# A change to a kernel

A Trainium2 kernel in Tile. Each change is traced through the code before it is run; then its result is given, and at the end why.

## The inputs

From the reference program:

~~~python
D_MODEL = 1024
BATCH = 1
SEQ = 512
DEPTH = 1
D_HEAD = 64
NSA_HEADS = 8
NSA_KV_HEADS = 2
NSA_GROUP = NSA_HEADS // NSA_KV_HEADS
D_NSA = NSA_HEADS * D_HEAD
D_KV = NSA_KV_HEADS * D_HEAD
N_BRANCH = 3
N_GATES = NSA_HEADS * N_BRANCH
CMP_BLOCK = 32
CMP_STRIDE = 16
CMP_HIDDEN = 256
SEL_BLOCK = 64
SEL_TOPK = 16
WINDOW = 512
Q_BLOCK = 64
GMLP_GROUPS = 8
GMLP_GROUP_DIM = 64
D_GMLP = GMLP_GROUPS * GMLP_GROUP_DIM
CHUNK = 128
D_MIX = D_NSA + D_GMLP
D_PROJ = D_NSA + 6 * D_KV + N_GATES + 2 * D_GMLP
SPLITS = (D_NSA, D_NSA + D_KV, D_NSA + 2 * D_KV, D_NSA + 3 * D_KV, D_NSA + 4 * D_KV, D_NSA + 5 * D_KV, D_NSA + 6 * D_KV, D_NSA + 6 * D_KV + N_GATES)
REL_BUCKETS = 32
REL_MAX_DIST = 128
D_FF = 2816
CONV_WIDTH = 3
EPS = 1e-6
NEG_INF = -1e30
FORCED_SCORE = 1e4
kernel_name = "hybrid_nsa_sgu_convffn_block"
_first_inputs = setup_inputs
_narrow_inputs = setup_inputs
~~~

The reference program's inputs, by name, type and shape:

~~~text
x: float32 [1, 512, 1024]
rel_bias: float32 [32, 8]
attn_norm: float32 [1, 1024]
w_in: float32 [1, 1024, 2328]
q_norm: float32 [1, 64]
k_norm_cmp: float32 [1, 64]
k_norm_slc: float32 [1, 64]
k_norm_win: float32 [1, 64]
cmp_pe_k: float32 [1, 32, 64]
cmp_w1_k: float32 [1, 2048, 256]
cmp_b1_k: float32 [1, 256]
cmp_w2_k: float32 [1, 256, 64]
cmp_pe_v: float32 [1, 32, 64]
cmp_w1_v: float32 [1, 2048, 256]
cmp_b1_v: float32 [1, 256]
cmp_w2_v: float32 [1, 256, 64]
sgu_norm: float32 [1, 512]
sgu_w: float32 [1, 8, 128, 128]
sgu_b: float32 [1, 8, 128]
w_out: float32 [1, 1024, 1024]
ffn_norm: float32 [1, 1024]
w_up: float32 [1, 1024, 5632]
conv_w: float32 [1, 3, 5632]
conv_b: float32 [1, 5632]
w_down: float32 [1, 2816, 1024]
~~~

## The kernel

This version passes the check below.

~~~python
import math
from contextlib import ExitStack
import numpy as np
import concourse.bass as bass
import concourse.tile as tile
from concourse import mybir
F32 = mybir.dt.float32
FR = mybir.dt.float32r
AF = mybir.ActivationFunctionType
OP = mybir.AluOpType
AX = mybir.AxisListType
T, D = 512, 1024
NT, KD = T // 128, D // 128
H, G, R, DH = 8, 2, 4, 64
FF = 2816
NF = FF // 128
EPS = 1e-6
NEG = -1e30
NB = (T - 32) // 16 + 1
CW = 528
GP, AS = 1, 1
BW = 656
SPLIT = {"q": (0, 512), "kc": (512, 128), "vc": (640, 128), "ks": (768, 128), "vs": (896, 128), "kw": (1024, 128),
         "vw": (1152, 128), "gl": (1280, 24), "u": (1304, 512), "v": (1816, 512)}
COLS = {}
_n = 0
for _name, _w in (("an", KD), ("fn", KD), ("qn", 1), ("kn", 3), ("b1", 4), ("pe", 32), ("sb", H), ("cv", 4 * 2 * NF)):
    COLS[_name] = (_n, _w)
    _n += _w
NCOLS = _n
CI, CM, CF = 0, 128, 256
NCONST = 256 + 2 * NB
def block_kernel(tc, xp, cols, consts, onehot, rel, sgn, sgw, win, w1, w2, wout, wup, wdn, outT):
    nc = tc.nc
    V, S, P, TE, LD = nc.vector, nc.scalar, nc.gpsimd, nc.tensor, nc.sync
    ctx = ExitStack()
    main = ctx.enter_context(tc.tile_pool(name="main", bufs=1))
    stream = ctx.enter_context(tc.tile_pool(name="stream", bufs=3))
    dram = ctx.enter_context(tc.tile_pool(name="dram", bufs=1, space=bass.MemoryType.DRAM))
    psum = ctx.enter_context(tc.tile_pool(name="psum", bufs=1, space=bass.MemoryType.PSUM))
    BANKS = {"acc": 2, "qk": 2, "tr": 2, "pv": 2}
    def bank(tag, shape=None):
        return psum.tile(shape or [128, 512], F32, name=tag, tag=tag, bufs=BANKS[tag])
    def f(ap):
        return ap.bitcast(F32)
    def split(hi, lo, src, eng=None):
        S.activation(hi, src, AF.Copy)
        (eng or V).tensor_tensor(lo, src, f(hi), OP.subtract)
    def split_scaled(hi, lo, src, scale):
        S.activation(hi, src, AF.Identity, scale=scale)
        V.scalar_tensor_tensor(lo, src, scale, f(hi), op0=OP.mult, op1=OP.subtract)
    def load_w(src, shape, eng=None):
        raw = stream.tile([128] + shape, F32, name="w_raw", tag="raw", bufs=3)
        LD.dma_start(raw, src)
        hi = stream.tile([128] + shape, FR, name="w_hi", tag="hi", bufs=3)
        lo = stream.tile([128] + shape, FR, name="w_lo", tag="lo", bufs=3)
        split(hi, lo, raw, eng)
        return hi, lo
    order = [(win["A"][p], [2, 512]) for p in range(1, 4)] + [(win["B"][p], [2, 256]) for p in range(4)]
    order += [(win["C"][p], [2, 280]) for p in range(4)]
    order += [(win["H"][c][p], [4, 256], P if c > 0 and GP else V) for c in range(5) for p in range(2)]
    order += [(wout[h][p], [4, 256], P if h and GP else V) for h in (1, 0) for p in range(4)]
    order += [(wup[j], [KD, 128]) for j in range(2 * NF)]
    order += [(wdn[h][p], [2, 512]) for h in range(2) for p in range(NF // 2)]
    ready = []
    def next_w(ahead=1):
        while len(ready) <= ahead and order:
            ready.append(load_w(*order.pop(0)))
        return ready.pop(0)
    def mm3(out, st, mv, first, last):
        TE.matmul(out, st[0], mv[0], start=first, stop=False)
        TE.matmul(out, st[0], mv[1], start=False, stop=False)
        TE.matmul(out, st[1], mv[0], start=False, stop=last)
    col = main.tile([128, NCOLS], F32, name="col")
    LD.dma_start(col, cols)
    def C(name, j=0, n=1):
        o = COLS[name][0]
        return col[:, o + j:o + j + n]
    cst = main.tile([128, NCONST], F32, name="cst")
    ident = cst[:, CI:CI + 128]
    half = main.tile([128, 16], F32, name="half")
    P.memset(half, -0.5)
    ones = main.tile([128, 2], F32, name="ones")
    P.memset(ones, 1.0)
    def rsqrt(dst, src, mean):
        n = src.shape[-1]
        p = src.shape[0]
        V.tensor_scalar(dst, src, mean, EPS, op0=OP.mult, op1=OP.add)
        P.tensor_tensor(dst, dst, half[:p, :n], OP.pow)
    att_s = ExitStack()
    att = att_s.enter_context(tc.tile_pool(name="att", bufs=1))
    ht = (main.tile([128, KD, T], FR, name="ht_hi", tag="a16"), main.tile([128, KD, T], FR, name="ht_lo", tag="b16"))
    QT = att.tile([128, H, T], FR, name="QT")
    KT = att.tile([128, 2, G, 2, T], FR, name="KT")
    KC = att.tile([128, G, 2, 32], FR, name="KC")
    VT = att.tile([128, NT, 2, G, 2, DH], FR, name="VT")
    VC = att.tile([32, G, 2, DH], FR, name="VC")
    bias = att.tile([128, H, CW], F32, name="bias")
    gates = att.tile([128, NT, 24], F32, name="gates")
    rstd = main.tile([128, NT], F32, name="rstd")
    qg = att.tile([128, 1], F32, name="qg")
    wbuf = att.tile([128, 2, 2, 4, 256], FR, name="wbuf", tag="oa")
    uvp_s = ExitStack()
    uvp = uvp_s.enter_context(tc.tile_pool(name="uvp", bufs=1))
    u_t = uvp.tile([128, NT, 512], F32, name="u_t")
    s1_s = ExitStack()
    s1 = s1_s.enter_context(tc.tile_pool(name="s1", bufs=1, side="right"))
    sc_s = ExitStack()
    sc = sc_s.enter_context(tc.tile_pool(name="sc", bufs=1))
    w = (stream.tile([128, 2, 512], FR, name="w_hi", tag="hi", bufs=3),
         stream.tile([128, 2, 512], FR, name="w_lo", tag="lo", bufs=3))
    ssq = s1.tile([128, T], F32, name="ssq")
    wA = [w]
    raw = stream.tile([128, 2, 512], F32, name="w_raw", tag="raw", bufs=3)
    for k in range(KD):
        xk = s1.tile([128, T], F32, name="xk", bufs=4)
        LD.dma_start(xk, xp[k])
        if k < 2:
            LD.dma_start(raw[:, k], win["A"][0][:, k])
            split(w[0][:, k], w[1][:, k], raw[:, k])
        elif k % 2 == 0:
            wA.append(next_w(0))
        split_scaled(ht[0][:, k, :], ht[1][:, k, :], xk, C("an", k))
        if k == 0:
            S.activation(ssq, xk, AF.Square)
        else:
            S.activation(xk, xk, AF.Square)
            V.tensor_tensor(ssq, ssq, xk, OP.add)
    LD.dma_start(cst, consts)
    def proj(n, acc, w=None, between=()):
        between = iter(between)
        for p in range(KD // 2):
            hi, lo = w[p] if w else next_w()
            for i in range(NT):
                for q in range(2):
                    k = 2 * p + q
                    s = slice(i * 128, (i + 1) * 128)
                    mm3(acc[i][:, :n], (ht[0][:, k, s], ht[1][:, k, s]), (hi[:, q, :], lo[:, q, :]),
                        k == 0, k == KD - 1)
            for _ in range(2):
                next(between, None)
    oh = s1.tile([33, BW], F32, name="oh")
    LD.dma_start(oh, onehot)
    rb = s1.tile([33, H], F32, name="rb")
    LD.dma_start(rb[:32], rel)
    P.memset(rb[32:33], NEG)
    accs = [bank("acc"), bank("acc"), bank("qk"), bank("qk")]
    proj(512, accs, wA)
    pss = bank("pv")
    for i in range(NT):
        TE.matmul(pss[:, i:i + 1], ssq[:, i * 128:(i + 1) * 128], ones[:, :1], start=True, stop=True)
    tmp = s1.tile([128, NT], F32, name="rs_t")
    V.tensor_copy(tmp, pss[:, :NT])
    rsqrt(rstd, tmp, 1.0 / D)
    V.tensor_scalar(qg, C("qn"), DH ** -0.5, None, op0=OP.mult)
    bsb = s1.tile([H, BW], F32, name="bsb")
    for o, n in ((0, 512), (512, BW - 512)):
        pb = bank("tr")
        TE.matmul(pb[:H, :n], rb, oh[:, o:o + n], start=True, stop=True)
        V.tensor_copy(bsb[:, o:o + n], pb[:H, :n])
    bd = dram.tile([H, 128, BW], F32, name="bd")
    LD.dma_start(bd, bsb[:, None, :].to_broadcast([H, 128, BW]))
    for h in range(H):
        LD.dma_start(bias[:, h], bass.AP(tensor=bd.tensor, offset=bd.offset + h * 128 * BW + 127,
                                         ap=[[BW - 1, 128], [1, CW]]))
    for i in range(NT):
        s = slice(i * 128, (i + 1) * 128)
        pr = s1.tile([128, 2, 2, G, DH], F32, name="prA", tag="t2k", bufs=3)
        S.activation(pr.rearrange("p a b g d -> p (a b g d)"), accs[i], AF.Copy, scale=rstd[:, i:i + 1])
        kk = pr[:, 0].rearrange("p b g d -> p (b g) d")
        sq = s1.tile([128, 4, DH], F32, name="ksq", tag="t1k", bufs=2)
        S.activation(sq, kk, AF.Square)
        ss = s1.tile([128, 4], F32, name="kss", bufs=2)
        V.tensor_reduce(ss, sq, AX.X, OP.add)
        rsqrt(ss, ss, 1.0 / DH)
        kn = s1.tile([128, 4, 2, DH], F32, name="kn", tag="t2k", bufs=3)
        pt = bank("tr")
        for j in range(4):
            V.tensor_scalar(kn[:, j], kk[:, j][:, None, :].to_broadcast([128, 2, DH]), ss[:, j:j + 1], None, op0=OP.mult)
            TE.transpose(pt[:, j * 128:(j + 1) * 128], kn[:, j].rearrange("p u d -> p (u d)"), ident)
        for br in range(2):
            t3 = pt[:, br * 256:br * 256 + 256].rearrange("p (g t) -> p g t", g=G)
            split_scaled(KT[:, br, :, 0, s], KT[:, br, :, 1, s], t3, C("kn", 1 + br))
        split(VT[:, i, :, :, 0], VT[:, i, :, :, 1], pr[:, 1])
    TTr = sc.tile([128, 2, 8, G, 32], F32, name="TTr")
    w2t = sc.tile([128, 2, 2, DH], F32, name="w2t")
    st32 = sc.tile([32, 2, G, DH], F32, name="st32")
    def compress(kv):
        tv = sc.tile([128, 16, G, NB], F32, name="tv")
        for hf in range(2):
            P.tensor_tensor(tv[:, hf * 8:hf * 8 + 8], TTr[:, kv, :, :, hf:hf + NB],
                            C("pe", 16 * kv + 8 * hf, 8)[:, :, None, None].to_broadcast([128, 8, G, NB]), OP.add)
        tt = sc.tile([128, 16, 2, G, NB], FR, name="tt", bufs=2)
        split(tt[:, :, 0], tt[:, :, 1], tv)
        yield
        ph = bank("pv")
        for c in range(4):
            raw = stream.tile([128, 4, 256], F32, name="w_raw", tag="raw", bufs=3)
            LD.dma_start(raw, w1[kv][c])
            hi, lo = wbuf[:, c % 2, 0], wbuf[:, c % 2, 1]
            split(hi, lo, raw)
            for q in range(4):
                s = 4 * c + q
                lh = tt[:, s].rearrange("p l g n -> p (l g n)")
                TE.matmul(ph[:4 * NB, :256], lh, hi[:, q, :], start=(s == 0), stop=False)
                TE.matmul(ph[:4 * NB, :256], lh, lo[:, q, :], start=False, stop=(s == 15))
            yield
        hs = sc.tile([4 * NB, 256], F32, name="hs", tag="hs")
        V.tensor_copy(hs, ph[:4 * NB, :256])
        pf = ph[:, 256:384]
        gh = sc.tile([128, 2, 2 * NB], F32, name="gh", tag="hs")
        for q in range(2):
            TE.matmul(pf[:, q * 64:q * 64 + 2 * NB], hs[:, q * 128:(q + 1) * 128], cst[:4 * NB, CF:CF + 2 * NB],
                      start=True, stop=True)
        for q in range(2):
            S.activation(gh[:, q], pf[:, q * 64:q * 64 + 2 * NB], AF.Gelu_apprx_tanh, bias=C("b1", 2 * kv + q))
        po = ph[:, 384:512]
        for g in range(G):
            for q in range(2):
                TE.matmul(po[:NB, g * DH:(g + 1) * DH], gh[:, q, g * NB:(g + 1) * NB], w2t[:, kv, q],
                          start=(q == 0), stop=(q == 1))
        V.tensor_copy(st32[:NB, kv], po[:NB, :128].rearrange("p (g d) -> p g d", g=G))
        if kv == 1:
            split(VC[:, :, 0], VC[:, :, 1], st32[:, 1])
            return
        ksq = sc.tile([32, G, DH], F32, name="kcsq", tag="hs")
        S.activation(ksq, st32[:, 0], AF.Square)
        kss = sc.tile([32, G], F32, name="kcss")
        V.tensor_reduce(kss, ksq, AX.X, OP.add)
        rsqrt(kss, kss, 1.0 / DH)
        kcn = sc.tile([32, G, 2, DH], F32, name="kcn", tag="hs")
        for g in range(G):
            V.tensor_scalar(kcn[:, g], st32[:, 0, g][:, None, :].to_broadcast([32, 2, DH]), kss[:, g:g + 1], None,
                            op0=OP.mult)
        pt = ph[:, 256:320]
        for g in range(G):
            TE.transpose(pt[:, g * 32:(g + 1) * 32], kcn[:, g].rearrange("p u d -> p (u d)"), ident[:32, :32])
        split_scaled(KC[:, :, 0], KC[:, :, 1], pt[:, :64].rearrange("p (g n) -> p g n", g=G), C("kn", 0))
    LD.dma_start(w2t, w2)
    P.memset(st32, 0.0)
    accs = [bank("acc"), bank("acc"), bank("qk"), bank("qk")]
    proj(256, accs)
    for i in range(NT):
        pr = s1.tile([128, 256], F32, name="prB", tag="t2k", bufs=3)
        S.activation(pr, accs[i][:, :256], AF.Copy, scale=rstd[:, i:i + 1])
        pt = bank("tr")
        for kv in range(2):
            TE.transpose(pt[:, kv * 128:(kv + 1) * 128], pr[:, kv * 128:(kv + 1) * 128], ident)
        for kv in range(2):
            src = pt[:, kv * 128:(kv + 1) * 128].rearrange("p (a s u) -> p u s a", s=8, u=2)
            for g in range(G):
                for u in range(2):
                    e = S.copy if u else V.tensor_copy
                    e(TTr[u * 64:(u + 1) * 64, kv, :, g, i * 8:(i + 1) * 8], src[g * 64:(g + 1) * 64, u])
    accs = [bank("acc"), bank("acc"), bank("qk"), bank("qk")]
    proj(280, accs)
    def q_prep(pool, i, g, acc):
        s = slice(i * 128, (i + 1) * 128)
        pr = pool.tile([128, R, DH], F32, name="prC", tag="t1k", bufs=4)
        S.activation(pr.rearrange("p h d -> p (h d)"), acc[:, :256], AF.Copy, scale=rstd[:, i:i + 1])
        sq = pool.tile([128, R, DH], F32, name="qsq", tag="t1k", bufs=4)
        S.activation(sq, pr, AF.Square)
        ss = pool.tile([128, R], F32, name="qss", bufs=2)
        V.tensor_reduce(ss, sq, AX.X, OP.add)
        rsqrt(ss, ss, 1.0 / DH)
        V.tensor_tensor(pr, pr, ss[:, :, None].to_broadcast([128, R, DH]), OP.mult)
        pt = acc[:, :256] if g else bank("tr")
        for j in range(2):
            TE.transpose(pt[:, j * 128:(j + 1) * 128], pr[:, 2 * j:2 * j + 2].rearrange("p h d -> p (h d)"), ident)
        p3 = pt[:, :256].rearrange("p (j t) -> p j t", j=2)
        for u in range(2):
            a, b = slice(u * 64, u * 64 + 64), slice((1 - u) * 64, (1 - u) * 64 + 64)
            hs = slice(g * R + u, g * R + R, 2)
            S.activation(QT[a, hs, s], p3[a], AF.Identity, scale=qg[a])
            V.scalar_tensor_tensor(QT[b, hs, s], p3[a], qg[a], f(QT[a, hs, s]), op0=OP.mult, op1=OP.subtract)
    def half_chunk():
        w = [next_w(), next_w()]
        for i in range(NT):
            s = slice(i * 128, (i + 1) * 128)
            acc = bank("acc")
            for k in range(KD):
                hi, lo = w[k // 4]
                mm3(acc[:, :256], (ht[0][:, k, s], ht[1][:, k, s]), (hi[:, k % 4], lo[:, k % 4]), k == 0, k == KD - 1)
            yield i, acc
    for i in range(NT):
        q_prep(sc, i, 0, accs[i])
        V.tensor_scalar(gates[:, i], accs[i][:, 256:280], rstd[:, i:i + 1], None, op0=OP.mult)
    V.tensor_scalar(gates, gates, -1.0, 80.0, op0=OP.mult, op1=OP.min)
    S.activation(gates, gates, AF.Exp)
    V.tensor_scalar(gates, gates, 1.0, None, op0=OP.add)
    V.reciprocal(gates, gates)
    V.memset(gates[:31, 0, :].rearrange("p (h b) -> p h b", b=3)[:, :, 0:1], 0.0)
    def u_chunk(c):
        for i, acc in half_chunk():
            S.activation(u_t[:, i, c * 256:(c + 1) * 256], acc[:, :256], AF.Copy, scale=rstd[:, i:i + 1])
            yield
    def q_chunk():
        for i, acc in half_chunk():
            q_prep(sc, i, 1, acc)
            yield
    qc = q_chunk()
    for kv in range(2):
        for n, _ in enumerate(compress(kv)):
            if n % 2 == 0:
                next(qc, None)
    for _ in qc:
        pass
    sc_s.close()
    s1_s.close()
    s2_s = ExitStack()
    s2 = s2_s.enter_context(tc.tile_pool(name="s2", bufs=1, side="right", reuse_waits="tile"))
    pl_s, pr_s = ExitStack(), ExitStack()
    big_p = pl_s.enter_context(tc.tile_pool(name="big_p", bufs=1, reuse_waits="tile"))
    small_p = pr_s.enter_context(tc.tile_pool(name="small_p", bufs=1, side="right", reuse_waits="tile"))
    oa = att.tile([128, 2, 4, T], FR, name="oa", tag="oa")
    o_a = (oa[:, 0], oa[:, 1])
    pvs = {}
    def scores(i, g, br):
        n = 8 * (i + 1)
        L = 128 * (i + 1)
        c0 = 384 - 128 * i
        qs = slice(i * 128, (i + 1) * 128)
        nm = s2.tile([128, R], F32, name="nm", bufs=3)
        sm = s2.tile([128, R], F32, name="sm", bufs=3)
        gv = gates[:, i, g * 12:(g + 1) * 12].rearrange("p (r b) -> p r b", b=3)[:, :, br]
        if br == 0:
            PC = s2.tile([128, R, 32], F32, name="PC", bufs=2)
            pc = bank("qk")[:, :R * 32].rearrange("p (r n) -> p r n", r=R)
            for r in range(R):
                for l in range(2):
                    TE.matmul(pc[:, r, :n], QT[:, g * R + r, qs], KC[:, g, l, :n], start=(l == 0), stop=(l == 1))
            cb = bias[:, g * R:(g + 1) * R, c0 + 31:c0 + 31 + 16 * (n - 1) + 1:16]
            V.tensor_tensor(PC[:, :, :n], pc[:, :, :n], cb, OP.add)
            V.tensor_reduce(nm, PC[:, :, :n], AX.X, OP.max)
            V.tensor_tensor(PC[:, :, :n], PC[:, :, :n], nm[:, :, None].to_broadcast([128, R, n]), OP.subtract)
            S.activation(PC[:, :, :n], PC[:, :, :n], AF.Exp)
            V.tensor_reduce(sm, PC[:, :, :n], AX.X, OP.add)
            V.reciprocal(sm, sm)
            V.tensor_tensor(sm, sm, gv, OP.mult)
            V.tensor_tensor(PC[:, :, :n], PC[:, :, :n], sm[:, :, None].to_broadcast([128, R, n]), OP.mult)
            return PC
        if i < 2:
            PP = small_p.tile([128, R, T // 2], F32, name="PPs", bufs=3)
        else:
            PP = big_p.tile([128, R, T], F32, name="PP", bufs=3)
        for r in range(R):
            h = g * R + r
            pq = bank("qk")
            for l in range(2):
                TE.matmul(pq[:, :L], QT[:, h, qs], KT[:, br - 1, g, l, :L], start=(l == 0), stop=(l == 1))
            V.tensor_tensor_reduce(PP[:, r, :L], pq[:, :L], bias[:, h, c0:c0 + L], -1.0, 3e38,
                                   OP.add, OP.min, nm[:, r:r + 1])
            S.activation(PP[:, r, :L], PP[:, r, :L], AF.Exp, bias=nm[:, r:r + 1], scale=-1.0, accum_out=sm[:, r:r + 1])
        V.reciprocal(sm, sm)
        V.tensor_tensor(sm, sm, gv, OP.mult)
        for r in range(R):
            if br == 2 and AS:
                S.activation(PP[:, r, :L], PP[:, r, :L], AF.Copy, scale=sm[:, r:r + 1])
            else:
                V.tensor_scalar(PP[:, r, :L], PP[:, r, :L], sm[:, r:r + 1], None, op0=OP.mult)
        return PP
    def mix(i, g, br, PP):
        n = 8 * (i + 1) if br == 0 else 128
        if br == 1:
            pvs[i, g] = bank("pv")
        pv = pvs[i, g]
        for s in range(i + 1 if br else 1):
            pt = bank("tr")
            for r in range(R):
                TE.transpose(pt[:n, r * 128:(r + 1) * 128], PP[:, r, s * 128:s * 128 + n], ident)
            th = s2.tile([128, 512], FR, name="th", bufs=2)
            tl = s2.tile([128, 512], FR, name="tl", bufs=2)
            split(th[:n], tl[:n], pt[:n])
            lh = (VT[:, s, br - 1, g] if br else VC[:n, g]).rearrange("p l d -> p (l d)")
            TE.matmul(pv, lh, th[:n], start=(br == 1 and s == 0), stop=False)
            TE.matmul(pv, lh, tl[:n], start=False, stop=(br == 0))
        if br:
            return
        qs = slice(i * 128, (i + 1) * 128)
        ot = s2.tile([64, 512], F32, name="ot", tag="sc2", bufs=2)
        S.activation(ot, pv[64:128], AF.Copy)
        of = s2.tile([128, 2, 128], F32, name="of", bufs=1)
        for u in range(2):
            V.tensor_tensor(of[u * 64:(u + 1) * 64], pv[:64].rearrange("p (k u t) -> p u k t", u=2, k=2)[:, u],
                            ot.rearrange("p (k u t) -> p u k t", u=2, k=2)[:, u], OP.add)
        split(o_a[0][:, 2 * g:2 * g + 2, qs], o_a[1][:, 2 * g:2 * g + 2, qs], of)
    x2_box = {}
    def w_out(src, tags):
        x2 = x2_box["x2"]
        for c in range(4):
            hi, lo = next_w()
            for q in range(2):
                n = 2 * c + q
                acc = bank(tags[n % len(tags)])
                s = slice(q * 128, (q + 1) * 128)
                for k in range(4):
                    mm3(acc, (hi[:, k, s], lo[:, k, s]), (src[0][:, k], src[1][:, k]), k == 0, k == 3)
                V.tensor_tensor(x2[:, n], acc, x2[:, n], OP.add)
                yield n
    def side_work():
        for c in range(2):
            yield from u_chunk(c)
        yield
        pr_s.close()
        pv_pool = s2_s.enter_context(tc.tile_pool(name="pv_pool", bufs=1, side="right", reuse_waits="tile"))
        v_t = pv_pool.tile([128, NT, 512], F32, name="v_t")
        for c in range(2):
            for i, acc in half_chunk():
                S.activation(v_t[:, i, c * 256:(c + 1) * 256], acc[:, :256], AF.Copy, scale=rstd[:, i:i + 1])
                yield
        sgnb = pv_pool.tile([128, 512], F32, name="sgnb")
        LD.dma_start(sgnb, bass.AP(tensor=sgn.tensor, offset=sgn.offset, ap=[[0, 128], [1, 512]]))
        wm = stream.tile([128, H, 128], F32, name="wm", tag="raw", bufs=3)
        LD.dma_start(wm, sgw)
        P.tensor_tensor(wm, wm, cst[:, CM:CM + 128][:, None, :].to_broadcast([128, H, 128]), OP.mult)
        S.activation(v_t, v_t, AF.Gelu_apprx_tanh)
        S.activation(u_t, u_t, AF.Gelu_apprx_tanh)
        vs = s2.tile([128, NT], F32, name="vs")
        for i in range(NT):
            sq = s2.tile([128, 512], F32, name="vsq", tag="sc2", bufs=2)
            S.activation(sq, v_t[:, i], AF.Square, accum_out=vs[:, i:i + 1])
        rsqrt(vs, vs, 1.0 / 512)
        for i in range(NT):
            V.scalar_tensor_tensor(v_t[:, i], v_t[:, i], vs[:, i:i + 1], sgnb, op0=OP.mult, op1=OP.mult)
        yield
        for g in range(8):
            pz = bank("acc")
            TE.matmul(pz[:, :256], wm[:, g], v_t[:, :, g * 64:(g + 1) * 64], start=True, stop=True)
            V.scalar_tensor_tensor(u_t[:, :, g * 64:(g + 1) * 64], pz[:, :256].rearrange("p (c e) -> p c e", c=NT),
                                   C("sb", g), u_t[:, :, g * 64:(g + 1) * 64], op0=OP.add, op1=OP.mult)
        os = main.tile([128, 2, 4, T], FR, name="os", tag="b16")
        for k in range(4):
            pt = bank("acc")
            for i in range(NT):
                TE.transpose(pt[:, i * 128:(i + 1) * 128], u_t[:, i, k * 128:(k + 1) * 128], ident)
            split(os[:, 0, k], os[:, 1, k], pt)
        yield
        x2_box["x2"] = main.tile([128, KD, T], F32, name="x2", tag="a16")
        LD.dma_start(x2_box["x2"], xp.rearrange("k p t -> p k t"))
        for _ in w_out((os[:, 0], os[:, 1]), ("acc",)):
            yield
    steps = [(0, 0, 1), (0, 0, 2), (1, 0, 1), (1, 0, 2), (0, 0, 0), (1, 0, 0)]
    steps += [(i, g, br) for i, g in ((0, 1), (1, 1), (2, 0), (2, 1), (3, 0), (3, 1)) for br in (1, 2, 0)]
    plan = [0, 1, 1, 1, 1, 1] + [1, 1, 0] + [1, 1, 1] + [2, 1, 1] + [2, 2, 1] + [2, 2, 1] + [2, 2, 0]
    side = side_work()
    prev = None
    for st, cnt in zip(steps, plan):
        cur = scores(*st)
        if prev:
            mix(*prev)
        prev = (*st, cur)
        for _ in range(cnt):
            next(side, None)
    mix(*prev)
    for _ in side:
        pass
    x2 = x2_box["x2"]
    s2_s.close()
    pl_s.close()
    uvp_s.close()
    hp = ctx.enter_context(tc.tile_pool(name="hp", bufs=1, side="right"))
    h2 = (hp.tile([128, KD, T], FR, name="h2_hi"), hp.tile([128, KD, T], FR, name="h2_lo"))
    RB = hp.tile([128, T], F32, name="RB")
    ssum = hp.tile([128, T], F32, name="ssum")
    sqn = hp.tile([128, T], F32, name="sqn")
    for n in w_out(o_a, ("acc", "qk")):
        split_scaled(h2[0][:, n], h2[1][:, n], x2[:, n], C("fn", n))
        if n == 0:
            P.tensor_tensor(ssum, x2[:, n], x2[:, n], OP.mult)
        else:
            P.tensor_tensor(sqn, x2[:, n], x2[:, n], OP.mult)
            P.tensor_tensor(ssum, ssum, sqn, OP.add)
    att_s.close()
    s3 = ctx.enter_context(tc.tile_pool(name="s3", bufs=1))
    gA = main.tile([128, 8, T], FR, name="gA", tag="b16")
    gB = s3.tile([128, NF - 8, T], FR, name="gB")
    gL = s3.tile([128, NF, T], FR, name="gL")
    gt = ([gA[:, j] if j < 8 else gB[:, j - 8] for j in range(NF)], [gL[:, j] for j in range(NF)])
    def row_scale():
        r2 = s3.tile([128, NT], F32, name="r2")
        pr2 = bank("tr")
        for i in range(NT):
            TE.matmul(pr2[:, i:i + 1], ssum[:, i * 128:(i + 1) * 128], ones[:, :1], start=True, stop=True)
        V.tensor_copy(r2, pr2[:, :NT])
        rsqrt(r2, r2, 1.0 / D)
        prb = bank("tr")
        for i in range(NT):
            TE.matmul(prb[:, i * 128:(i + 1) * 128], r2[:, i:i + 1].to_broadcast([128, 128]), ident, start=True, stop=True)
        S.activation(RB, prb, AF.Copy)
    upt = [[s3.tile([128, T + 2], F32, name=f"up{w}{b}") for b in range(2)] for w in range(2)]
    for w in range(2):
        for b in range(2):
            P.memset(upt[w][b][:, :2], 0.0)
    def up_mm(j, w):
        hi, lo = next_w()
        acc = bank(("acc", "qk")[w])
        for k in range(KD):
            mm3(acc, (hi[:, k], lo[:, k]), (h2[0][:, k], h2[1][:, k]), k == 0, k == KD - 1)
        return acc
    for j in range(NF):
        pa = [up_mm(j, 0), up_mm(j, 1)]
        if j == 0:
            row_scale()
        cv = []
        for w in range(2):
            u = upt[w][j % 2]
            V.tensor_tensor(u[:, 2:], pa[w], RB, OP.mult)
            c = s3.tile([128, T], F32, name=f"cv{w}", bufs=1)
            n = w * NF + j
            S.activation(c, u[:, 2:], AF.Identity, bias=C("cv", 4 * n + 3), scale=C("cv", 4 * n + 2))
            V.scalar_tensor_tensor(c, u[:, 1:T + 1], C("cv", 4 * n + 1), c, op0=OP.mult, op1=OP.add)
            V.scalar_tensor_tensor(c, u[:, :T], C("cv", 4 * n), c, op0=OP.mult, op1=OP.add)
            cv.append(c)
        S.activation(cv[1], cv[1], AF.Silu)
        V.tensor_tensor(cv[0], cv[0], cv[1], OP.mult)
        split(gt[0][j], gt[1][j], cv[0])
    for nh in range(2):
        acc = [bank(t) for t in (("tr", "tr", "pv", "pv"), ("acc", "acc", "qk", "qk"))[nh]]
        for p in range(NF // 2):
            hi, lo = next_w()
            for n in range(4):
                for q in range(2):
                    k = 2 * p + q
                    s = slice(n * 128, (n + 1) * 128)
                    mm3(acc[n], (hi[:, q, s], lo[:, q, s]), (gt[0][k], gt[1][k]), k == 0, k == NF - 1)
        for n in range(4):
            m = nh * 4 + n
            V.tensor_tensor(x2[:, m], acc[n], x2[:, m], OP.add)
            LD.dma_start(outT[m], x2[:, m])
    ctx.close()
def bucket(dist):
    d = np.maximum(dist, 1).astype(np.float32)
    lb = 16 + (np.log(d / np.float32(16)) / np.float32(math.log(128 / 16)) * np.float32(16)).astype(np.int32)
    return np.where(dist < 16, np.maximum(dist, 0), np.clip(lb, 16, 31))
def kernel(**inputs):
    import concourse.bacc as bacc
    from concourse.bass_utils import run_bass_kernel_spmd as run
    a = {k: np.asarray(v) for k, v in inputs.items()}
    c = np.ascontiguousarray
    def colz(v):
        return v.reshape(-1, 128).T
    def dup(v):
        return np.concatenate([v, v])[:, None]
    xp = c(a["x"][0].T.reshape(KD, 128, T))
    cv = np.stack([a["conv_w"][0][0], a["conv_w"][0][1], a["conv_w"][0][2], a["conv_b"][0]], -1)
    cv = cv.reshape(2 * NF, 128, 4).transpose(1, 0, 2).reshape(128, -1)
    pe = [a[n][0].reshape(16, 128).T for n in ("cmp_pe_k", "cmp_pe_v")]
    cols = c(np.concatenate(
        [colz(a["attn_norm"][0]), colz(a["ffn_norm"][0]), dup(a["q_norm"][0]),
         dup(a["k_norm_cmp"][0]), dup(a["k_norm_slc"][0]), dup(a["k_norm_win"][0]),
         colz(a["cmp_b1_k"][0]), colz(a["cmp_b1_v"][0]), pe[0], pe[1], a["sgu_b"][0].T, cv], axis=1))
    consts = np.zeros((128, NCONST), np.float32)
    consts[:, :128] = np.eye(128)
    consts[:, 128:256] = np.triu(np.ones((128, 128)))
    consts[:2 * NB, 256:] = np.eye(2 * NB)
    consts[2 * NB:4 * NB, 256:] = np.eye(2 * NB)
    y = np.arange(BW)
    dist = 511 - y
    onehot = np.zeros((33, BW), np.float32)
    onehot[np.where(dist < 0, 32, bucket(dist)), y] = 1.0
    w_in = a["w_in"][0]
    def pick(names):
        return np.concatenate([w_in[:, SPLIT[n][0]:SPLIT[n][0] + SPLIT[n][1]] for n in names], axis=1)
    def pairs(w):
        return w.reshape(KD // 2, 2, 128, -1).transpose(0, 2, 1, 3)
    q0 = np.concatenate([w_in[:, :256], pick(["gl"])], axis=1)
    rest = np.concatenate([w_in[:, 256:512], pick(["u", "v"])], axis=1)
    win = {"A": c(pairs(pick(["ks", "kw", "vs", "vw"]))), "B": c(pairs(pick(["kc", "vc"]))), "C": c(pairs(q0)),
           "H": c(rest.reshape(2, 4, 128, 5, 256).transpose(3, 0, 2, 1, 4))}
    w1 = c(np.stack([a["cmp_w1_k"][0], a["cmp_w1_v"][0]]).reshape(2, 4, 4, 128, 256).transpose(0, 1, 3, 2, 4))
    w2 = c(np.stack([a["cmp_w2_k"][0], a["cmp_w2_v"][0]]).reshape(2, 2, 128, 64).transpose(2, 0, 1, 3))
    wout = c(a["w_out"][0].reshape(2, 4, 128, 4, 256).transpose(0, 3, 2, 1, 4))
    wup = c(a["w_up"][0].reshape(KD, 128, 2, NF, 128).transpose(3, 2, 1, 0, 4).reshape(2 * NF, 128, KD, 128))
    wdn = c(a["w_down"][0].reshape(NF // 2, 2, 128, 2, 512).transpose(3, 0, 2, 1, 4))
    arrays = {"xp": xp, "cols": cols, "consts": consts, "onehot": onehot, "rel": c(a["rel_bias"]),
              "sgn": c(a["sgu_norm"][0]), "sgw": c(a["sgu_w"][0].transpose(2, 0, 1)),
              "w1": w1, "w2": w2, "wout": wout, "wup": wup, "wdn": wdn}
    arrays.update({"win" + n: w for n, w in win.items()})
    nc = bacc.Bacc("TRN2", target_bir_lowering=False, num_devices=1)
    h = {n: nc.dram_tensor(n, v.shape, F32, kind="ExternalInput").ap() for n, v in arrays.items()}
    out = nc.dram_tensor("outT", (KD, 128, T), F32, kind="ExternalOutput").ap()
    with tile.TileContext(nc, schedule_with_timeline_sim=True) as tc:
        block_kernel(tc, h["xp"], h["cols"], h["consts"], h["onehot"], h["rel"], h["sgn"], h["sgw"],
                     {n: h["win" + n] for n in win}, h["w1"], h["w2"], h["wout"], h["wup"], h["wdn"], out)
    r = run(nc, [arrays], core_ids=[0])
    return c(np.asarray(r.results[0]["outT"]).reshape(D, T).T)[None]
~~~

## The check

Each version is built for the chip and then run in the instruction-level simulator with its race detector on. The run must end, and the outputs must be finite and agree with the reference within bounds. A version can fail by a data race, a semaphore race, a deadlock, NaN or inf, wrong values, a read of memory that it has not written, or a refusal by the build. The simulator fills memory that was never written with NaN and refuses most reads of bytes that still belong to an earlier tile. Tile gives a tile its slot at its first write; tiles of one tag take their slots in the order in which the code first writes them, while other ready work may be reordered; a deadlock over slots is found when the kernel is built. The race detector takes semaphore waits and drains, with what follows from them, as order. Queue order serves between TensorE's matmuls and transposes, except in the row-tile case below; on another engine it does not order a compute instruction's write after an earlier compute instruction's read, whatever the distance. It also counts as data races, when nothing orders them, two engines on one PSUM bank and 32-partition quadrant, reads included; two matmuls from different row tiles of one tiling mode into one bank and quadrant; and two Pool instructions in which different Q7 cores both read or both write the same 16 partitions, the cores being counted from each operand's start partition. A wait on an engine's compute instruction covers its earlier compute instructions. Most reads of SBUF or PSUM bytes last written under another tensor's name are refused, padding included.

## Change 1, to the kernel above

~~~diff
--- before.py
+++ after.py
@@ -18,7 +18,9 @@
 NEG = -1e30
 NB = (T - 32) // 16 + 1
 CW = 528
-GP, AS = 1, 1
+EP = [3, 3, 4, 4]
+SP = [1, 1] + [1, 1, 0] + [1, 1, 1] + [2, 1, 1] + [2, 2, 1] + [2, 2, 1] + [2, 2, 0]
+GP, AS, T1K, PPB = 1, 1, 4, 2
 BW = 656
 SPLIT = {"q": (0, 512), "kc": (512, 128), "vc": (640, 128), "ks": (768, 128), "vs": (896, 128), "kw": (1024, 128),
          "vw": (1152, 128), "gl": (1280, 24), "u": (1304, 512), "v": (1816, 512)}
@@ -56,9 +58,8 @@
         lo = stream.tile([128] + shape, FR, name="w_lo", tag="lo", bufs=3)
         split(hi, lo, raw, eng)
         return hi, lo
-    order = [(win["A"][p], [2, 512]) for p in range(1, 4)] + [(win["B"][p], [2, 256]) for p in range(4)]
-    order += [(win["C"][p], [2, 280]) for p in range(4)]
-    order += [(win["H"][c][p], [4, 256], P if c > 0 and GP else V) for c in range(5) for p in range(2)]
+    order = [(win["A"][p], [2, 512]) for p in range(1, 4)] + [(win["C"][p], [2, 280]) for p in range(4)]
+    order += [(win["H"][c][p], [4, 256], P if c > 1 and GP else V) for c in range(6) for p in range(2)]
     order += [(wout[h][p], [4, 256], P if h and GP else V) for h in (1, 0) for p in range(4)]
     order += [(wup[j], [KD, 128]) for j in range(2 * NF)]
     order += [(wdn[h][p], [2, 512]) for h in range(2) for p in range(NF // 2)]
@@ -239,32 +240,18 @@
     LD.dma_start(w2t, w2)
     P.memset(st32, 0.0)
     accs = [bank("acc"), bank("acc"), bank("qk"), bank("qk")]
-    proj(256, accs)
-    for i in range(NT):
-        pr = s1.tile([128, 256], F32, name="prB", tag="t2k", bufs=3)
-        S.activation(pr, accs[i][:, :256], AF.Copy, scale=rstd[:, i:i + 1])
-        pt = bank("tr")
-        for kv in range(2):
-            TE.transpose(pt[:, kv * 128:(kv + 1) * 128], pr[:, kv * 128:(kv + 1) * 128], ident)
-        for kv in range(2):
-            src = pt[:, kv * 128:(kv + 1) * 128].rearrange("p (a s u) -> p u s a", s=8, u=2)
-            for g in range(G):
-                for u in range(2):
-                    e = S.copy if u else V.tensor_copy
-                    e(TTr[u * 64:(u + 1) * 64, kv, :, g, i * 8:(i + 1) * 8], src[g * 64:(g + 1) * 64, u])
-    accs = [bank("acc"), bank("acc"), bank("qk"), bank("qk")]
     proj(280, accs)
     def q_prep(pool, i, g, acc):
         s = slice(i * 128, (i + 1) * 128)
-        pr = pool.tile([128, R, DH], F32, name="prC", tag="t1k", bufs=4)
+        pr = pool.tile([128, R, DH], F32, name="prC", tag="t1k", bufs=T1K)
         S.activation(pr.rearrange("p h d -> p (h d)"), acc[:, :256], AF.Copy, scale=rstd[:, i:i + 1])
-        sq = pool.tile([128, R, DH], F32, name="qsq", tag="t1k", bufs=4)
+        sq = pool.tile([128, R, DH], F32, name="qsq", tag="t1k", bufs=T1K)
         S.activation(sq, pr, AF.Square)
         ss = pool.tile([128, R], F32, name="qss", bufs=2)
         V.tensor_reduce(ss, sq, AX.X, OP.add)
         rsqrt(ss, ss, 1.0 / DH)
         V.tensor_tensor(pr, pr, ss[:, :, None].to_broadcast([128, R, DH]), OP.mult)
-        pt = acc[:, :256] if g else bank("tr")
+        pt = bank("tr")
         for j in range(2):
             TE.transpose(pt[:, j * 128:(j + 1) * 128], pr[:, 2 * j:2 * j + 2].rearrange("p h d -> p (h d)"), ident)
         p3 = pt[:, :256].rearrange("p (j t) -> p j t", j=2)
@@ -298,19 +285,24 @@
         for i, acc in half_chunk():
             q_prep(sc, i, 1, acc)
             yield
-    qc = q_chunk()
-    for kv in range(2):
-        for n, _ in enumerate(compress(kv)):
-            if n % 2 == 0:
-                next(qc, None)
-    for _ in qc:
-        pass
-    sc_s.close()
+    def kv_chunk():
+        for i, acc in half_chunk():
+            pr = sc.tile([128, 256], F32, name="prB", tag="t1k", bufs=T1K)
+            S.activation(pr, acc[:, :256], AF.Copy, scale=rstd[:, i:i + 1])
+            pt = bank("tr")
+            for kv in range(2):
+                TE.transpose(pt[:, kv * 128:(kv + 1) * 128], pr[:, kv * 128:(kv + 1) * 128], ident)
+            for kv in range(2):
+                src = pt[:, kv * 128:(kv + 1) * 128].rearrange("p (a s u) -> p u s a", s=8, u=2)
+                for g in range(G):
+                    for u in range(2):
+                        e = S.copy if u else V.tensor_copy
+                        e(TTr[u * 64:(u + 1) * 64, kv, :, g, i * 8:(i + 1) * 8], src[g * 64:(g + 1) * 64, u])
+            yield
     s1_s.close()
     s2_s = ExitStack()
     s2 = s2_s.enter_context(tc.tile_pool(name="s2", bufs=1, side="right", reuse_waits="tile"))
     pl_s, pr_s = ExitStack(), ExitStack()
-    big_p = pl_s.enter_context(tc.tile_pool(name="big_p", bufs=1, reuse_waits="tile"))
     small_p = pr_s.enter_context(tc.tile_pool(name="small_p", bufs=1, side="right", reuse_waits="tile"))
     oa = att.tile([128, 2, 4, T], FR, name="oa", tag="oa")
     o_a = (oa[:, 0], oa[:, 1])
@@ -340,7 +332,7 @@
             V.tensor_tensor(PC[:, :, :n], PC[:, :, :n], sm[:, :, None].to_broadcast([128, R, n]), OP.mult)
             return PC
         if i < 2:
-            PP = small_p.tile([128, R, T // 2], F32, name="PPs", bufs=3)
+            PP = small_p.tile([128, R, T // 2], F32, name="PPs", bufs=PPB)
         else:
             PP = big_p.tile([128, R, T], F32, name="PP", bufs=3)
         for r in range(R):
@@ -397,6 +389,11 @@
                     mm3(acc, (hi[:, k, s], lo[:, k, s]), (src[0][:, k], src[1][:, k]), k == 0, k == 3)
                 V.tensor_tensor(x2[:, n], acc, x2[:, n], OP.add)
                 yield n
+    def early_work():
+        yield from q_chunk()
+        yield from kv_chunk()
+        for kv in range(2):
+            yield from compress(kv)
     def side_work():
         for c in range(2):
             yield from u_chunk(c)
@@ -439,11 +436,25 @@
         LD.dma_start(x2_box["x2"], xp.rearrange("k p t -> p k t"))
         for _ in w_out((os[:, 0], os[:, 1]), ("acc",)):
             yield
-    steps = [(0, 0, 1), (0, 0, 2), (1, 0, 1), (1, 0, 2), (0, 0, 0), (1, 0, 0)]
+    steps = [(0, 0, 1), (0, 0, 2), (1, 0, 1), (1, 0, 2)]
+    plan = EP
+    early = early_work()
+    prev = None
+    for st, cnt in zip(steps, plan):
+        cur = scores(*st)
+        if prev:
+            mix(*prev)
+        prev = (*st, cur)
+        for _ in range(cnt):
+            next(early, None)
+    for _ in early:
+        pass
+    sc_s.close()
+    big_p = pl_s.enter_context(tc.tile_pool(name="big_p", bufs=1, reuse_waits="tile"))
+    steps = [(0, 0, 0), (1, 0, 0)]
     steps += [(i, g, br) for i, g in ((0, 1), (1, 1), (2, 0), (2, 1), (3, 0), (3, 1)) for br in (1, 2, 0)]
-    plan = [0, 1, 1, 1, 1, 1] + [1, 1, 0] + [1, 1, 1] + [2, 1, 1] + [2, 2, 1] + [2, 2, 1] + [2, 2, 0]
+    plan = SP
     side = side_work()
-    prev = None
     for st, cnt in zip(steps, plan):
         cur = scores(*st)
         if prev:
@@ -564,9 +575,9 @@
     def pairs(w):
         return w.reshape(KD // 2, 2, 128, -1).transpose(0, 2, 1, 3)
     q0 = np.concatenate([w_in[:, :256], pick(["gl"])], axis=1)
-    rest = np.concatenate([w_in[:, 256:512], pick(["u", "v"])], axis=1)
-    win = {"A": c(pairs(pick(["ks", "kw", "vs", "vw"]))), "B": c(pairs(pick(["kc", "vc"]))), "C": c(pairs(q0)),
-           "H": c(rest.reshape(2, 4, 128, 5, 256).transpose(3, 0, 2, 1, 4))}
+    rest = np.concatenate([w_in[:, 256:512], pick(["kc", "vc", "u", "v"])], axis=1)
+    win = {"A": c(pairs(pick(["ks", "kw", "vs", "vw"]))), "C": c(pairs(q0)),
+           "H": c(rest.reshape(2, 4, 128, 6, 256).transpose(3, 0, 2, 1, 4))}
     w1 = c(np.stack([a["cmp_w1_k"][0], a["cmp_w1_v"][0]]).reshape(2, 4, 4, 128, 256).transpose(0, 1, 3, 2, 4))
     w2 = c(np.stack([a["cmp_w2_k"][0], a["cmp_w2_v"][0]]).reshape(2, 2, 128, 64).transpose(2, 0, 1, 3))
     wout = c(a["w_out"][0].reshape(2, 4, 128, 4, 256).transpose(0, 3, 2, 1, 4))
~~~

### Trace

1. The hunks, in order.
   - Constants: adds `EP`, `SP`, `T1K=4` and `PPB=2`.
   - `order`: drops `win["B"]`; `H` has six chunks, with split engine `P` from c=2.
   - Stage 1: the `proj(256, accs)` block and its `prB` transposes into `TTr` go away.
   - `q_prep`: tag `t1k` keeps 4 buffers; `pt` is always `bank("tr")`.
   - Drain of `compress` and `q_chunk` removed; `kv_chunk` is added (tags `acc`, `tr`, `t1k` in `sc`). `s1` closes first, and `sc` stays open.
   - `PPs` goes from 3 buffers to 2.
   - `early_work` chains `q_chunk`, `kv_chunk` and both `compress` calls.
   - Main loop: four steps run beside `early`, then `sc_s.close()`, `big_p` opens, and the remaining steps use `SP`.
   - Host: `rest` gains `kc` and `vc`, reshaped to six chunks.

2. Do the weights still meet their users? A has 3 entries after the hand-loaded one, C has 4, and H has 12. `half_chunk` takes two entries per chunk: q, kv, u, u, v, v. The host columns are 256 + 256 + 512 + 512 = 1536 = 6·256, in that order. The kv chunk holds kc in columns 0–127 and vc in 128–255, as the transpose slices expect. This part agrees.

3. Is `TTr` complete before `compress` reads it? In `kv_chunk`, i=0 writes last-axis columns 0–7 and i=3 writes 24–31. For each i, both kv, both g and both u halves are covered. `tv` reads `hf:hf + NB`, which is 0–30 and 1–31. All of these are written under `TTr`. The `S.copy` and `V.tensor_copy` instructions share a PSUM bank on different partition halves or in turn, and Tile serializes same-bank pairs. Closed.

4. Space with `sc`, `s2` and `small_p` all open, in bytes per partition padded to 32.
   - main: 960 + 1280 + 64 + 32 + 32 + 16384 + 16384 = 35136.
   - stream: 9·4096 = 36864.
   - att: 16384 + 16384 + 512 + 8192 + 1024 + 16896 + 384 + 32 + 16384 = 76192.
   - uvp: 8192. Subtotal: 156384.
   - sc: `TTr` 4096, `w2t` 1024, `st32` 1024, `tv` 3968, `tt` 15872, `hs` 1024, `kcss` 32, `t1k` 4096, `qss` 64; total 31200. Running total: 187584.
   - s2: `nm` and `sm` 192, `PC` 1024, `th` and `tl` 8192, `sc2` 4096, `of` 1024, `vs` 32; total 14560.
   - small_p: 2·4096 = 8192. Sum: 210336.

   The Trainium skill's SBUF page gives about 208 KiB usable. The sum fits by about 2,500. The earlier phase has 187584 plus s1 (2048 + 8192 + 2624 + 32 + 32 + 2624 + 6144 + 2048 + 64 = 23808), which is 211392 and fits by about 1,400. The later phase has 156384 + 24576 + 14560 + 8192 = 203712. After `small_p` closes, `pv_pool` adds 10240 and gives 205760. Every phase fits.

5. Pool nesting. `sc` is the top of the left side when it closes, because `s2` and `small_p` are on the right and `big_p` has not opened. The first four steps have i < 2, so `big_p` is not named before it exists.

6. Tag `oa`: `oa = att.tile(...)` is now called before `compress` writes `wbuf`, and they share one slot. The slot comes at first write. `oa` is first written by `split(o_a[0]...` in `mix(0,0,0)`, which is traced after `for _ in early: pass`. All `wbuf` uses come earlier in the code, so the order is `wbuf` then `oa`. No overlap arises here.

7. Trips of `early`. `q_chunk` yields 4 times, `kv_chunk` 4, and each `compress` 5 (once after `tt`, then four c trips). `EP` gives 3, 3, 4, 4.
   - Step (0,0,1): `scores`, then nexts 1–3 (q).
   - Step (0,0,2): `scores`, `mix(0,0,1)`, then nexts 4–6 (q and kv).
   - Step (1,0,1): `scores`, `mix(0,0,2)`, then nexts 7–10. Nexts 7 and 8 are kv, 9 is the `tt` of compress 0, and 10 is its c=0.
   - Step (1,0,2): `scores`, `mix(1,0,1)`, then nexts 11–14. Nexts 11–13 are c=1 to 3; 14 is the tail of compress 0 and the `tt` of compress 1.
   - Drain: the rest of compress 1.

8. Tag `pv` has two banks (`"pv": 2`). Its tiles up to the drain, in order of first write, are as follows.
   - `pss`, which is finished after `V.tensor_copy(tmp, pss[:, :NT])`.
   - `pvs[0,0]`, from `if br == 1: pvs[i, g] = bank("pv")` in `mix(0,0,1)`.
   - `ph` of compress 0, at next 10.
   - `pvs[1,0]`, in `mix(1,0,1)`.
   - `ph` of compress 1, in the drain.

   With `pvs[0,0]` in one bank, `ph` of compress 0 takes the other.

9. Can `pvs[1,0]` get a bank? It is coded before c=1 to 3 of compress 0, yet other ready work may pass it. Nothing in compress 0 reads `pvs[1,0]`. Compress 0 can finish with `split_scaled(KC...)` and free its bank, and `pvs[1,0]` then takes it. This interleaving alone does not settle a cycle.

10. Can `ph` of compress 1 get a bank? Both banks are now held, by `pvs[0,0]` and `pvs[1,0]`. The last accesses of `pvs[0,0]` are in `mix(0,0,0)`: `TE.matmul(pv, lh, th[:n]...)`, then `S.activation(ot, pv[64:128], AF.Copy)` and the read of `pv[:64]`. There `lh` is `VC[:n, g]`. `pvs[1,0]` likewise ends only in `mix(1,0,0)`, with the same `VC`.

11. Who writes `VC`? Only `split(VC[:, :, 0], VC[:, :, 1], st32[:, 1])` in compress 1. That needs `st32[:, 1]` from `po = ph[:, 384:512]`, which is the very `ph` still waiting for a bank. The chain is: `ph` waits for the release of `pvs[0,0]` or `pvs[1,0]`; each waits for a matmul on `VC`; `VC` waits for `ph`.

12. Could reordering let `ph` of compress 1 go before `pvs[1,0]`? First writes within one tag follow code order, and `mix(1,0,1)` is traced before the drain. Every schedule therefore meets the circle. The removed block had run both `compress` calls before the first `mix`, so no open `pvs` tile existed then.

13. Remaining places. `t1k` has 4 buffers: `q_prep` takes two per trip and `prB` one, and each is freed by its own trip. `PPs` has 2 buffers with `cur` and `prev` live, and `scores` of the third step waits only for the `mix` of the first, whose `pv` and `VT` are available. The `tr` and `acc` tiles are short-lived. None of these adds a hold.

14. Weighing. Space is tight but adds up under the limit, and the weight order and `TTr` coverage hold. The circle on tag `pv` is certain on every schedule and precedes any result. The forecast is a deadlock over slots, found when the kernel is built.

Verdict before the run: it deadlocks (chance of passing: 3 in 100).

### Result

The version deadlocked.

~~~text
DeadlockException: Deadlock detected!
Tile x2_2604 (needed by I-2605, InstDMACopy from kernel.py::436) is waiting for a slot of tag 'a16' of pool 'main' (bufs=1); all of that tag's slots are held by ht_hi_76.
Tile pv_1206 (needed by I-1211, InstMatmult from kernel.py::206) is waiting for a slot of tag 'pv' (without tag= or offset=, a tile's tag is its name) of pool 'psum' (bufs=2); all of that tag's slots are held by pv_1116, pv_811.
Tile th_1525 (needed by I-1527, InstActivation from kernel.py::49) is waiting for a slot of tag 'th' (without tag= or offset=, a tile's tag is its name) of pool 's2' (bufs=2); all of that tag's slots are held by th_1378, th_1451.
Tile tr_1617 (needed by I-1618, InstMatmult from kernel.py::362) is waiting for a slot of tag 'tr' (without tag= or offset=, a tile's tag is its name) of pool 'psum' (bufs=2); all of that tag's slots are held by tr_1520, tr_1577.
Tile qk_1832 (needed by I-1833, InstMatmult from kernel.py::342) is waiting for a slot of tag 'qk' (without tag= or offset=, a tile's tag is its name) of pool 'psum' (bufs=2); all of that tag's slots are held by qk_1822, qk_1827.
Tile acc_2124 (needed by I-2125, InstMatmult from kernel.py::72) is waiting for a slot of tag 'acc' (without tag= or offset=, a tile's tag is its name) of pool 'psum' (bufs=2); all of that tag's slots are held by acc_1972, acc_2051.
Tile w_raw_2245 (needed by I-2246, InstDMACopy from kernel.py::56) is waiting for a slot of tag 'raw' of pool 'stream' (bufs=3); all of that tag's slots are held by w_raw_1231, w_raw_1243, w_raw_2239.
Tile w_hi_2241 (needed by I-2243, InstActivation from kernel.py::49) is waiting for a slot of tag 'hi' of pool 'stream' (bufs=3); all of that tag's slots are held by w_hi_1643, w_hi_1962, w_hi_1968.
If the tiles on a line above must be live at the same time, raise bufs= for their tag or give some of them another tag.
  line 593, in kernel: with tile.TileContext(nc, schedule_with_timeline_sim=True) as tc:
~~~

## Trying a fix

Steps 10 to 12 found it: pv_1206 is `ph` of the second `compress`, and its holders pv_811 and pv_1116 fit `pvs[0, 0]` and `pvs[1, 0]`. A repair must keep `ph` off tag `pv`; `acc` is free between `kv_chunk` and `u_chunk`.

~~~diff
--- before.py
+++ after.py
@@ -195,5 +195,5 @@
         split(tt[:, :, 0], tt[:, :, 1], tv)
         yield
-        ph = bank("pv")
+        ph = bank("acc")
         for c in range(4):
             raw = stream.tile([128, 4, 256], F32, name="w_raw", tag="raw", bufs=3)
~~~

On `acc`, both `ph` tiles follow the `kv_chunk` accumulators, which are freed by their copies into `prB`, and precede those of `u_chunk`. Neither `ph` needs an open `pvs` tile, so `VC` gets written and both `pv` banks come free. PSUM still has eight banks, and SBUF totals are unchanged, peaking at 211392 bytes of about 208 KiB. The remaining risk is a fault in the new interleaving that the deadlock hid; none is visible in the code. Chance of passing: 88 in 100.

The patched version passed the check.

The run confirms that the slot circle is gone and that no other fault stops the check; the patched version was not run on a chip. The patch cures the fault and keeps the interleaving. It gives up one thing: while `ph` is live, it holds one of the two `acc` banks, so the first `u_chunk` accumulators may have to wait for it. No hunk was tested alone. The sentence "A repair must keep `ph` off tag `pv`" is too strict: coding the first write of the second `ph` ahead of `mix(1, 0, 1)` would also break this circle, because that `ph` could then follow the first `ph` into the bank that `pvs[0, 0]` does not hold.

## Why change 1 failed

The deciding rule is the build's slot rule, given under "The check": a tile takes its slot at its first write, and tiles of one tag are first written in code order. A wait for a slot therefore becomes a deadlock when the holders can be freed only by work that needs the waiting tile. Before the change, both `compress` calls were coded ahead of every `mix`, so `VC` never waited behind an open `pvs` tile.

On a chip. The build stops while the instructions are being ordered, so no program exists and nothing reaches a chip.

The trace in hindsight. The forecast was right, and steps 8, 10, 11 and 12 decided it; they hold. The recount of `EP` (3, 3, 4, 4 against yields of 4, 4, 5 and 5) and of the byte totals agrees. The passing run of the patched version settles the doubts on space, the `order` list, `TTr` coverage, the shared `oa` slot and two `PPs` buffers, for the simulator check only. No second fault showed.

To carry over. When work that produces an operand is moved among code that keeps tiles open, in PSUM or in SBUF, list the tiles of each tag in order of first write. Check whether the producer must wait for a slot whose holders can all be freed only by work that needs its product.
